# A change to a kernel

A Trainium2 kernel in Tile. Each change is traced through the code before it is run; then its result is given, and at the end why.

## The inputs

From the reference program:

~~~python
D_MODEL = 1024
BATCH = 1
SEQ = 512
DEPTH = 2
CTX_LEN = 256
GRID_W = 64
HEAD_DIM = 64
N_HEADS_A = 8
N_KV_A = 2
N_HEADS_B = 8
N_KV_B = 2
WINDOW = 128
BLOCK = 128
D_FF = -(-8 * D_MODEL // (3 * 256)) * 256
ROPE_THETA = 10000.0
NORM_EPS = 1e-6
NEG_INF = -1e30
Q_A = N_HEADS_A * HEAD_DIM
KV_A = N_KV_A * HEAD_DIM
Q_B = N_HEADS_B * HEAD_DIM
KV_B = N_KV_B * HEAD_DIM
IN_SIZES = (Q_A, KV_A, KV_A, Q_B, KV_B, KV_B, D_MODEL, D_MODEL)
IN_COLS = Q_A + 2 * KV_A + Q_B + 2 * KV_B + 2 * D_MODEL
ROPE_BASE = 10000.0
RW_HEADS = 4
RW_HEAD_DIM = 64
RW_DIM = RW_HEADS * RW_HEAD_DIM
RW_DECAY_RANK = 32
RW_A_RANK = 32
RW_V_RANK = 32
RW_GATE_RANK = 64
RW_GN_EPS = 64e-5
RW_IN = 3 * RW_DIM + RW_DECAY_RANK + RW_A_RANK + RW_GATE_RANK
RET_HEADS = 4
RET_HEAD_DIM = 64
RET_DIM = RET_HEADS * RET_HEAD_DIM
RET_CHUNK = 128
RET_IN = 4 * RET_DIM
MLA_HEADS = 8
MLA_NOPE = 64
MLA_ROPE = 32
MLA_V = 64
MLA_Q_RANK = 384
MLA_KV_RANK = 256
MLA_DIM = MLA_HEADS * MLA_V
ATTN_BLOCK = 128
def setup_inputs(seed=0):
    out = dict(first_inputs(seed))
    for name, value in second_inputs(seed + 1).items():
        if name != "x":
            out[name + "_2"] = value
    return out
def setup_inputs(seed=0):
    import zlib
    import numpy as np
    out = dict(_drawn_inputs(seed))
    spreads = {}
    factors = {'b_ada': 2.802,
     'norm1_g': 8.0,
     'norm2_g': 4.044,
     'q_norm_g': 8.0,
     'k_norm_g': 8.0,
     'sink_a': 8.0,
     'rw_w2_2': 3.706,
     'rw_a0_2': 3.879,
     'rw_k_k_2': 3.875,
     'rw_gn_w_2': 2.873,
     'rw_gn_b_2': 8.0,
     'rw_v0_2': 200.0,
     'mla_q_norm_2': 7.486,
     'mla_kv_norm_2': 4.463,
     'rw_v1_2': 8.0,
     'rw_v2_2': 8.0}
    for name, (base, spread) in spreads.items():
        noise = np.random.default_rng([zlib.crc32(name.encode()), seed]).standard_normal(out[name].shape)
        drawn = base * np.exp(spread * noise) if base else spread * noise
        out[name] = jnp.asarray(drawn.astype(out[name].dtype))
    for name, factor in factors.items():
        out[name] = (out[name] * factor).astype(out[name].dtype)
    return out
~~~

## The kernel

This version passes the check below. Parts that the changes do not touch are left out, as marked.

~~~python
import itertools
import math
from contextlib import ExitStack
import numpy as np
import concourse.bass as bass
import concourse.tile as tile
from concourse import mybir
F32 = mybir.dt.float32
F32R = mybir.dt.float32r
BF16 = mybir.dt.bfloat16
I32 = mybir.dt.int32
AF = mybir.ActivationFunctionType
ALU = mybir.AluOpType
AX = mybir.AxisListType
PSUM = bass.MemoryType.PSUM
DRAM = bass.MemoryType.DRAM
T = 512
# ... lines 18 to 23 left out
TM_BUFS, QS_BUFS, RAW_BUFS, W_BUFS = 5, 3, 2, 3
# ... lines 25 to 27 left out
BASE = 8
# ... lines 29 to 39 left out
class Kern:
    def __init__(self, tc, d, out, ctx, V):
# ... lines 42 to 46 left out
        self.const = E(tc.tile_pool(name="const", bufs=1))
# ... lines 48 to 83 left out
    def bank(self, tag="b"):
        pool, n = self.banks[tag]
        return self.t(pool, [128, 1024 if tag.isupper() else 512], F32, tag, n)
    def t(self, pool, shape, dt=F32, tag="t", bufs=None):
        self.uid += 1
        return pool.tile(shape, dt, tag=tag, name=f"{tag}_{self.uid}", bufs=bufs)
    def one(self, pool, shape, dt=F32, name="o"):
# ... lines 91 to 97 left out
    def feat(self, pool, kt, keys, dt=F32, name="f"):
        return {k: [self.one(pool, [128, SEGN[k]], dt, name) for _ in range(kt)] for k in keys}
    def load_w(self, ap, pool=None):
        nc = self.nc
        kt = ap.shape[1]
# ... lines 103 to 115 left out
    def mm(self, out, l, r, start, stop):
        self.nc.tensor.matmul(out, l, r, start=start, stop=stop)
# ... lines 118 to 120 left out
        for _ in self.proj_steps(chunks, H, seg, ps):
# ... lines 122 to 169 left out
        for _ in range(3):
# ... lines 171 to 194 left out
    def silu_c(self, sp):
        nc, d, c = self.nc, self.d, self.const
        self.mod = [c.tile([128, 6, KD, 2], F32, name=f"mod{l}") for l in range(2)]
        row = self.one(sp, [4, 512], F32, "crow")
# ... lines 199 to 206 left out
        for i in range(4):
            ps, part = self.bank("p"), slice(512 * i, 512 * i + 512)
# ... lines 209 to 214 left out
    def start(self, sp, X, H):
# ... lines 216 to 218 left out
        def scaled(s, tag):
            nb = s.n // 128
            st, bc = self.bank(tag)[:, :nb], self.bank(tag)[:, :s.n]
# ... lines 222 to 248 left out
        A = self.one(self.const, [128, 2, KD], F32, "A")
# ... lines 250 to 252 left out
        W, ps = {}, {}
# ... lines 254 to 273 left out
        cs = []
        sums = [self.bank("g"), self.bank("g")]
# ... lines 276 to 296 left out
        for k in range(KD):
# ... lines 298 to 305 left out
            nc.vector.scalar_tensor_tensor(A[:, :, k], m[:, 1, k], b1[:, k:k + 1], self.vec[:, g0 + k:g0 + k + 1].to_broadcast([128, 2]),
                                           op0=ALU.add, op1=ALU.mult)
            split(LAT, k)
            for j, o in enumerate(W):
# ... lines 310 to 313 left out
        def context(values):
            norm = scaled(CTX, "g")
            for _ in range(3):
# ... lines 317 to 323 left out
    def ada_tile(self, l, w, k, raw, junk):
# ... lines 325 to 331 left out
        if k == KD - 1:
            b0 = self.V[f"b_ada{l}"] + w * KD
            nv = 1 if l == 1 and w >= 2 else 2
            nc.vector.tensor_tensor(m[:, w, :, :nv], m[:, w, :, :nv],
                                    self.vec[:, b0:b0 + KD].unsqueeze(2).to_broadcast([128, KD, nv]), op=ALU.add)
    def ada_some(self, n):
        nc, d = self.nc, self.d
        for _ in range(min(n, len(self.ada_todo))):
# ... lines 340 to 344 left out
    def mod_cols(self, l, which):
        nc, m = self.nc, self.mod[l]
        g0 = self.V["norm1" if which == 0 else "norm2"] + l * KD
        A = []
        for v in range(1 if l == 1 and which else 2):
            a = self.one(self.const, [128, KD], F32, "A")
            nc.vector.scalar_tensor_tensor(a, m[:, 3 * which + 1, :, v], 1.0, self.vec[:, g0:g0 + KD], op0=ALU.add, op1=ALU.mult)
            A.append(a)
        return A, m[:, 3 * which]
# ... lines 354 to 359 left out
    def rope(self, ps, tab, out, g=None):
# ... lines 361 to 371 left out
    def head_sums(self, st, sq):
        for b in range(sq.shape[1] // 128):
            self.mm(st[:, b, 0:2], sq[:, 128 * b:128 * b + 128], self.bones, True, True)
# ... lines 375 to 382 left out
    def normalised(self, pool, y, sums, nb, rd, out, q):
        nc = self.nc
        ps = self.bank("t")[:2 * nb, :128]
# ... lines 386 to 388 left out
        nc.scalar.copy(rc, ps)
# ... lines 390 to 392 left out
        for z in range(2):
            q.dma_start(out=bc[64 * z:64 * z + 64], in_=rd[z:z + 1].to_broadcast([64, nb, 128]))
# ... lines 395 to 398 left out
    def transposed(self, P, blocks, hi, lo, dst):
        nc = self.nc
        i = 0
        while i < len(blocks):
            left = len(blocks) - i
            most = (left + 1) // 2 if left > 4 else left
            grp = blocks[i:i + 1]
            while len(grp) < most and blocks[i + len(grp)][1] == grp[-1][1] + 1:
                grp.append(blocks[i + len(grp)])
            n = len(grp)
            ps = self.bank("t")
            for m, (c, _) in enumerate(grp):
                self.turn(ps[:, 128 * m:128 * m + 128], P[:, c:c + 128])
            src = ps[:, :128 * n].rearrange("p (a b) -> p a b", b=128)
            h, o = dst(hi, grp[0][1], n), dst(lo, grp[0][1], n)
            nc.scalar.copy(h, src)
            nc.vector.tensor_tensor(o, src, h.bitcast(F32), op=ALU.subtract)
            i += n
    def pv_out(self, ps, y, r0, n):
        nc, y = self.nc, y[r0:r0 + 64]
        nc.scalar.copy(y, ps[64:128, :n])
        nc.vector.tensor_tensor(y, ps[0:64, :n], y, op=ALU.add)
    def attention(self, l, br, pool, qd, kst, V, keep, rq, segs, B):
# ... lines 422 to 427 left out
        lag = PLAG[l]["AB".index(br)]
        steps = [[] for _ in range(sum(lag) + 1)]
        for h in range(8):
# ... lines 431 to 440 left out
            for pair in range(2):
                uses = {kb: [] for kb in range(6)}
                for ii in range(2):
                    i = 2 * pair + ii
                    S = self.bank("S")
                    Q = qs[:, 128 * i:128 * i + 128]
                    if br == "A":
# ... lines 448 to 454 left out
                    if br == "A" and i > 0:
                        masks.append((c0, self.mge))
                    if br == "A" and i < 3:
# ... lines 458 to 460 left out
                    for m, (cc, mk) in enumerate(masks):
# ... lines 462 to 467 left out
                    if br == "A":
# ... lines 469 to 471 left out
                    blocks = [(c0 + 128 * (kb - kb0), kb) for kb in range(kb0, kb1 + 1)] + [(512, 4), (640, 5)]
                    for _, kb in blocks:
                        uses[kb].append(ii)
                    def turned(P=P, blocks=blocks, ii=ii, pair=pair, out=out):
                        if ii == 0:
                            out[pair] = [self.t(pool, [128, 6, 256], F32R, "pt", B["pt"]) for _ in range(2)]
                        self.transposed(P, blocks, *out[pair], lambda t, kb, cnt: t[:, kb:kb + cnt, 128 * ii:128 * ii + 128])
                    steps[lag[0]].append(turned)
                    self.advance(steps)
                def values(pair=pair, uses=uses, h=h, a=a, kv=kv, yt=yt, out=out):
# ... lines 482 to 485 left out
                    for n_, kb in enumerate(order):
# ... lines 487 to 493 left out
            if CTX in segs:
                S = self.bank("S")
                for ii in range(2):
# ... lines 497 to 499 left out
                    if br == "A":
# ... lines 501 to 506 left out
                    if br == "A":
# ... lines 508 to 510 left out
                    def turned(P=P, ii=ii, out=out):
                        if ii == 0:
                            out[2] = [self.t(pool, [128, 6, 256], F32R, "pt", B["pt"]) for _ in range(2)]
# ... lines 514 to 531 left out
        for _ in self.fin:
# ... lines 533 to 539 left out
    def qk_tile(self, l, br, j, st, pool, H, segs, tabs, ptags, w=None, first=None, between=None):
        nc, V = self.nc, self.V
        w = w or self.ahead and self.ahead.pop(0) or self.load_w(self.d[f"wqk{l}"][(0 if br == "A" else 5) + j])
        t = self.t(pool, [128, 768], F32, "k", 2)
        g = None if br == "A" else V["k_norm" if j == 4 else "q_norm"] + 2 * l
        for s in segs:
# ... lines 546 to 553 left out
            if not ptags:
                cp = self.tm(s.n)
                nc.scalar.copy(cp, ps)
                ps = cp
            if br == "B":
                sq = self.t(pool, [128, 512], F32, "sq", 2)[:, :s.n]
                nc.scalar.activation(sq, ps, AF.Square)
                self.pend.append((sq, st[:, (o + s.off) // 128:(o + s.off + s.n) // 128]))
# ... lines 562 to 575 left out
            elif br == "A":
                nc.scalar.copy(dst, ps)
# ... lines 578 to 580 left out
    def mean_squares(self):
        sq, st = self.pend.pop(0)
        pst = self.bank("l")[:, :sq.shape[1] // 64].rearrange("p (b c) -> p b c", c=2)
        self.head_sums(pst, sq)
        self.nc.vector.tensor_scalar(st, pst, 1.0 / 64, EPS, op0=ALU.mult, op1=ALU.add)
    def k_proj(self, l, br, pool, sp, H, segs, tabs, ptags, B, w=None, first=None, between=None):
        nc = self.nc
        st = self.sml(12).rearrange("p (b c) -> p b c", c=2) if br == "B" else None
        k = yield from self.qk_tile(l, br, 4, st, sp, H, segs, tabs, ptags, w, first, between)
        if br == "B":
            while self.pend:
                self.mean_squares()
            r = self.rsqrt(st.rearrange("p b c -> p (b c)"), 12)
            for o, n in ((0, T), (T, C)):
                bc = self.bank("l")[:, :n]
                for b in range(n // 128):
                    for hh in range(2):
                        c = 2 * (o // 128 + b) + hh
                        self.mm(bc[64 * hh:64 * hh + 64, 128 * b:128 * b + 128], r[:, c:c + 1].to_broadcast([128, 64]),
# ... lines 600 to 605 left out
        for j in range(2):
            st = self.t(pool, [128, 2, 768], F32R, "kst", B["kst"])
            for z, src in enumerate((hi, lo)):
                for y in range(2):
                    nc.sync.dma_start(out=st[64 * y:64 * y + 64, z].bitcast(F32), in_=src[64 * j:64 * j + 64].bitcast(F32))
            out.append(st)
        return out
    def q_proj(self, l, br, pool, sp, H, segs, tabs, qd, ptags, norm=None, ws=None, first=None):
# ... lines 614 to 616 left out
        if br == "B":
            st = self.one(pool, [128, nb, 8], F32, "stB")
        for j in range(4):
            q = yield from self.qk_tile(l, br, j, st[:, :, 2 * j:2 * j + 2] if br == "B" else None, sp, H, segs, tabs, ptags,
# ... lines 621 to 624 left out
            if br == "A":
# ... lines 626 to 628 left out
            else:
                nc.scalar.copy(hi, q)
# ... lines 631 to 635 left out
            if l == 0 and br == "A":
                self.ada_some(1)
        if br == "A":
# ... lines 639 to 641 left out
        r = self.rsqrt(st.rearrange("p b c -> p (b c)"), nb * 8)
# ... lines 643 to 645 left out
    def tok_proj(self, ps, ws, H, s, b):
        i = 0
        for c in range(2):
            hi = ws[c][0].rearrange("p (a b) n -> p a (b n)", b=2)
            lo = ws[c][1].rearrange("p (a b) n -> p a (b n)", b=2)
            for kk in range(4):
                kt = 4 * c + kk
                xh, xl = (X[s][kt][:, 128 * b:128 * b + 128] for X in H)
# ... lines 654 to 657 left out
    def v_proj(self, l, pool, H, tag="t"):
# ... lines 659 to 661 left out
        for tb in range(6):
# ... lines 663 to 667 left out
            src = ps.rearrange("p (h d) -> p h d", d=64)
            nc.scalar.copy(v[:, :, 0:64], src)
            nc.vector.tensor_tensor(v[:, :, 64:128], src, v[:, :, 0:64].bitcast(F32), op=ALU.subtract)
            Vt.append(v)
        return Vt
    def gates(self, l, sp, H, segs, keep):
        nc = self.nc
        tot = keep.shape[3]
        for n in range(KD):
            for g in range(2):
                w = self.load_w(self.d[f"wg{l}"][n, g])
                st = self.t(sp, [128, 768], F32, "qs", QS_BUFS) if l == 0 else self.t(sp, [128, tot], F32, "gst", 3)
                big = None if self.filling else self.bank("S")
                for s in segs:
# ... lines 682 to 684 left out
                    nc.scalar.activation(st[:, o:o + s.n], ps, AF.Tanh, scale=0.5)
                nc.sync.dma_start(out=keep[n, g], in_=st)
# ... lines 687 to 719 left out
    def residual(self, wd, nkt, a, x, gcol, plan, done, norm=None, pre=None):
        nc = self.nc
        es = ExitStack()
        for ns, segs in plan:
# ... lines 724 to 731 left out
            for i, s in enumerate(segs):
                late = sum(n < KD - W_BUFS for n in ns) if i and len(ns) > 1 else 0
                for j, n in enumerate(ns[late:] + ns[:late]):
# ... lines 735 to 756 left out
    def ffn(self, wgu, wd, H, x, gcol, segs, start, last, parts, done, ada=0, scales=None, norm=None, after=None, pre=None, angles=False):
# ... lines 758 to 760 left out
        for pi, nf in enumerate(parts):
            with ExitStack() as es:
# ... lines 763 to 766 left out
                if pi == 0:
                    todo = start + todo[1 + max((f for f, _ in start), default=-1):]
                for i, (f, sg) in enumerate(todo):
# ... lines 770 to 811 left out
    def block1(self):
# ... lines 813 to 815 left out
        for l in range(2):
# ... lines 817 to 819 left out
            B = dict(kst=3 + l, pt=4, P=3, qst=2, yt=2)
            es_a, es_ps, es_p = (ExitStack() for _ in range(3))
# ... lines 822 to 828 left out
            tabs = [self.one(sp, [128, T], F32, "rope") for _ in range(2)]
# ... lines 830 to 834 left out
            if l == 0:
                self.psum(es_s, p=5, g=3)
                pre = self.pool(es_s, "pre", "right")
                with ExitStack() as es:
                    qs = [self.t(sp, [128, 768], F32, "qs", QS_BUFS) for _ in range(3)]
# ... lines 840 to 845 left out
                kA = self.run(self.k_proj(0, "A", kq, sp, H, segs, tabs, True, B, W[4], first[4], context(gen)))
                self.run(self.q_proj(0, "A", None, sp, H, segs, tabs, qd[0], True, None, W, first))
# ... lines 848 to 850 left out
            if l == 1:
                norm = self.mod_norm(X, accs, CTX, A, sh, H, "l", "t")
                self.run(self.q_proj(l, "A", None, sp, H, segs, tabs, qd[0], True, norm))
                kA = self.run(self.k_proj(l, "A", kp, sp, H, [LAT, CTX], tabs, True, B))
# ... lines 855 to 871 left out
            self.attention(l, "A", ap, qd[0], kA, VA, y[0], None, segs, B)
# ... lines 873 to 886 left out
            if l == 0:
# ... lines 888 to 891 left out
                X["ctx"] = [self.one(xcp, [128, C], F32, "xc") for _ in range(KD)]
# ... lines 893 to 897 left out
                for h in H:
                    h["ctx"] = [self.one(hp, [128, C], F32R, "hc") for _ in range(KD)]
# ... lines 900 to 914 left out
            A, sh = self.mod_cols(l, 1)
            self.residual(lambda n, k0, kn: d[f"wo{l}"][n][:, k0:k0 + kn], KD, H, X, self.gate_cols(l, 0),
                          self.plan(segs, [s0, s1], 5), done, self.mod_norm(X, accs, s0, A, sh, H, "b", "b"),
                          lambda: self.ahead.extend(self.load_w(d[f"wgu{l}"][0, i]) for i in range(2)))
            norm = self.mod_norm(X, accs, s1, A, sh, H, "b", "b")
            start = [(0, [s0]), (1, [s0, s1]), (0, [s1])]
            gt = lambda: self.gate_cols(l, 1)
            if l == 0:
                def after():
                    nonlocal A, sh
                    A, sh = self.mod_cols(1, 0)
                    return self.mod_norm(X, accs, LAT, A, sh, H, "b", "b")
# ... lines 927 to 960 left out
    def spread(self, r, tag, out):
        ps = self.bank(tag)
        self.spread_into(r, ps)
        self.nc.scalar.copy(out, ps)
    def spread_into(self, r, ps):
        for b in range(r.shape[1]):
            self.mm(ps[:, 128 * b:128 * b + 128], r[:, b:b + 1].to_broadcast([128, 128]), self.ident, True, True)
    def token_sums(self, accs, tag):
        st = self.bank(tag)
        for i, acc in enumerate(accs):
            for b in range(4):
                self.mm(st[:, 4 * i + b:4 * i + b + 1], acc[:, 128 * b:128 * b + 128], self.ones, True, True)
        return st
# ... lines 974 to 978 left out
    def angle_tables(self, pool, wk):
# ... lines 980 to 982 left out
        nc.sync.dma_start(out=pi_, in_=d["positions"].to_broadcast([128, T]))
# ... lines 984 to 1014 left out
        sn, cs = parts[1], rem
        nc.scalar.activation(cs, r, AF.Abs)
        nc.scalar.activation(sn, r, AF.Sin)
        h = self.vec[:, V + 1:V + 2]
        nc.scalar.activation(cs, cs, AF.Sin, bias=h, scale=-1.0)
        res = []
        for rows, n in ((0, 64), (64, 32)):
            tabs = []
            for src in (cs, sn):
                t = self.one(pool, [128, T], F32, "tab")
                for o in range(0, 128, n):
                    nc.sync.dma_start(out=t[o:o + n], in_=src[rows:rows + n])
# ... lines 1027 to 1029 left out
    def head_rstd(self, sqs, scale, eps, tag, floor=None):
        nc = self.nc
        n = len(sqs)
        pst = self.bank(tag)[:, :8 * n].rearrange("p (j b c) -> p j b c", b=4, c=2)
        for j, sq in enumerate(sqs):
            self.head_sums(pst[:, j], sq)
        v = self.sml(8 * n)
        flat = pst.rearrange("p j b c -> p (j b c)")
# ... lines 1038 to 1043 left out
        for j in range(n):
            ps = self.bank(tag)
            for b in range(4):
                for h in range(2):
                    c = 8 * j + 2 * b + h
                    self.mm(ps[64 * h:64 * h + 64, 128 * b:128 * b + 128], r[:, c:c + 1].to_broadcast([128, 64]), self.ident, True, True)
# ... lines 1050 to 1053 left out
        ps = self.bank(tag or next(self.lb))
# ... lines 1055 to 1071 left out
    def rwkv(self, l, pool, r, k, v, mis, mix, vf, C2):
        nc, V, vec = self.nc, self.V, self.vec
        col = lambda nm, j: vec[:, V[nm] + 2 * l + j:V[nm] + 2 * l + j + 1]
        S = lambda: self.t(pool, [128, T + 1], F32, "s", 8)[:, :T]
        rw2 = C2["rw2"][l]
# ... lines 1077 to 1096 left out
        else:
            ps = self.bank("r")
            for j in range(2):
                self.mm(ps[0:32], C2["v1"][:, j], v[j], j == 0, j == 1)
            lr = S()
            nc.scalar.copy(lr[0:32], ps[0:32])
            hv = self.one(pool, [128, 2], F32, "hv")
            nc.vector.tensor_scalar(hv, vec[:, V["rw_v0"]:V["rw_v0"] + 2], 0.5, None, op0=ALU.mult)
            for j in range(2):
# ... lines 1106 to 1108 left out
                self.mm(ps, C2["v2"][:, 128 * j:128 * j + 128], lr[0:32], True, True)
# ... lines 1110 to 1114 left out
        return [lambda j=j: self.rwkv_pair(l, j, pool, S, col, half, rw2, r[j], k[j], v[j], kkn[j], mis, mix[j], C2) for j in range(2)]
    def rwkv_pair(self, l, j, pool, S, col, half, rw2, r, k, v, kkn, mis, mix, C2):
        nc = self.nc
        v4 = lambda t: t.rearrange("p (u t) -> p u t", t=128)
        v8 = lambda t: t.rearrange("p (c t) -> p c t", t=64)
        js = slice(128 * j, 128 * j + 128)
        hs = [slice(0, 64), slice(64, 128)]
        us = [slice(128 * u, 128 * u + 128) for u in range(4)]
        hu = [(h, u) for u in range(4) for h in range(2)]
        R = lambda: self.bank("r")
        ps = R()
        self.mm(ps, rw2[0:32, js], mis[0:32], True, True)
        lw = S()
        nc.scalar.activation(lw, ps, AF.Tanh, bias=half[:, j:j + 1], scale=0.5)
        nc.vector.tensor_scalar(lw, lw, 1.0, -0.5 * math.exp(-0.5), op0=ALU.add, op1=ALU.mult)
        ps = R()
        self.mm(ps, rw2[32:64, js], mis[32:64], True, True)
        a = S()
        nc.scalar.activation(a, ps, AF.Tanh, bias=half[:, 2 + j:3 + j], scale=0.5)
        nc.vector.tensor_scalar(a, a, 0.5, 0.5, op0=ALU.mult, op1=ALU.add)
        L = S()
        nc.vector.tensor_tensor_scan(L, C2["reset"], lw, 0.0, op0=ALU.mult, op1=ALU.add)
        D = S()
        nc.vector.tensor_tensor(v8(D), v8(L), v8(L)[:, :, 31:32].to_broadcast([128, 8, 64]), op=ALU.subtract)
        Es = self.t(pool, [128, 8], F32, "Es", 2)
        nc.vector.tensor_tensor(Es[:, 0:7], v8(D)[:, 0:7, 63], v8(L)[:, 1:8, 31], op=ALU.add)
        nc.scalar.activation(Es[:, 0:7], Es[:, 0:7], AF.Exp)
        nc.vector.tensor_tensor(lw, D, lw, op=ALU.subtract)
        nc.scalar.activation(lw, lw, AF.Exp)
        nc.scalar.activation(L, D, AF.Exp)
        nc.scalar.activation(D, D, AF.Exp, scale=-1.0)
        e0, e1, em = lw, L, D
        km = S()
        nc.vector.tensor_scalar(km, a, -1.0, col("rw_k_a", j), op0=ALU.add, op1=ALU.mult)
        nc.vector.scalar_tensor_tensor(km, km, 1.0, k, op0=ALU.add, op1=ALU.mult)
        ZR = self.t(pool, [128, 4, 2, 128], F32, "zr", 1)
        nc.vector.scalar_tensor_tensor(ZR[:, :, 0], v4(kkn), -1.0, v4(e0), op0=ALU.mult, op1=ALU.mult)
        nc.gpsimd.tensor_tensor(ZR[:, :, 1], v4(r), v4(e1), op=ALU.mult)
        bt, kt = S(), S()
# ... lines 1154 to 1169 stand in the diff
            for u in range(4):
                self.turn(ps[:, us[u]], src[:, us[u]])
            t = self.t(pool, [128, T], F32, "tok", 3)
            nc.scalar.copy(t, ps)
            tok.append(v4(t))
        VT, BtT, KtT = tok
        BB = [v4(self.t(pool, [128, T], F32, "BB", 2)) for _ in range(2)]
        ps = R()
        for u in range(4):
            self.turn(ps[:, us[u]], ZR[:, u, 0])
        for h in range(2):
# ... lines 1181 to 1187 stand in the diff
        ps = R()
# ... lines 1189 to 1203 stand in the diff
            row, pr = C8("row", 8), C8("pr", 2)
            n = BASE - 1 - m
            nc.vector.stream_shuffle(row[:, :, m + 1:], nb[:, :, m + 1:], [p // BASE * BASE + m for p in range(32)])
# ... lines 1207 to 1214 stand in the diff
            part = lambda t, z: t.rearrange("p e (n z b) -> p e n z b", z=2, b=b)[:, :, :, z]
            pv = lambda p: p.rearrange("p (e n b) -> p e n b", e=4, b=b)
            for h in range(2):
# ... lines 1218 to 1232 stand in the diff
        WU = []
# ... lines 1234 to 1240 stand in the diff
        M, G = S(), S()
        par_of = lambda t, par, nu: t.rearrange("p (u z t) -> p u z t", z=2, t=64)[:, 0:nu, par]
        psg, psm = [R(), R()], [None, None]
        for u in range(4):
            o = slice(64 * u, 64 * u + 64)
            for h in range(2):
                for par in range(2 if u < 3 else 1):
                    rs = hs[par]
                    self.mm(psg[par][hs[h], o], BtT[rs, u, hs[h]], WU[h][rs, u, 64:128], True, False)
                    self.mm(psg[par][hs[h], o], KtT[rs, u, hs[h]], VT[rs, u, hs[h]], False, True)
        es = Es.rearrange("p (u z) -> p u z", z=2)
        for par in range(2):
            nu = 4 - par
            src = v8(psg[par])[:, 0:nu]
            nc.vector.tensor_tensor(par_of(G, par, nu), src, es[:, 0:nu, par].unsqueeze(2).to_broadcast([128, nu, 64]), op=ALU.mult)
        psm = [R(), R()]
        for u in range(4):
            o = slice(64 * u, 64 * u + 64)
            for h in range(2):
                for par in range(2 if u < 3 else 1):
                    rs = hs[par]
                    self.mm(psm[par][hs[h], o], WU[h][rs, u, 0:64], BtT[rs, u, hs[h]], True, True)
        for par in range(2):
            nu = 4 - par
            src = v8(psm[par])[:, 0:nu]
            nc.vector.tensor_tensor(par_of(M, par, nu), src, C2["i2"].unsqueeze(1).to_broadcast([128, nu, 64]), op=ALU.add)
        st = [None, v8(G)[:, 0]]
        Sa = S()
        for c in range(1, 7):
            ps = R()[:, 0:64]
            for h in range(2):
# ... lines 1272 to 1293 stand in the diff
        sq = S()
        nc.scalar.activation(sq, y, AF.Square)
        bc = self.head_rstd([sq], 1.0 / 64, 64e-5, "r")[0]
        nc.vector.scalar_tensor_tensor(y, y, col("rw_gn_w", j), bc, op0=ALU.mult, op1=ALU.mult)
        nc.vector.scalar_tensor_tensor(y, y, col("rw_gn_b", j), bon, op0=ALU.add, op1=ALU.add)
        ps = R()
        self.mm(ps, rw2[64:128, js], mis[64:128], True, True)
        nc.vector.tensor_tensor(y, y, ps, op=ALU.mult)
        nc.sync.dma_start(out=mix, in_=y)
    def ret_inputs(self, l, pools, H, bc, r, tab):
        nc = self.nc
        qk = [None] * 4
        for i, j in enumerate((0, 2, 1, 3)):
# ... lines 1307 to 1329 left out
    def mla_inputs(self, l, pool, H, bc, tab, dst, acc, bl):
# ... lines 1331 to 1339 left out
        def latents(nm, j0, n):
            g0 = self.V[f"mla_{nm}_norm"] + n * l
            hi, lo = [], []
            for j in range(n):
# ... lines 1344 to 1347 left out
                a, b = (self.t(pool, [128, T], F32R, "lat", 8) for _ in range(2))
# ... lines 1349 to 1399 left out
    def retention(self, l, pool, src, mix):
        nc = self.nc
        qk, vs, gs = src
        tags = itertools.cycle("llm")
        for p in range(2):
# ... lines 1405 to 1408 left out
            for j in range(4):
                n = T - 128 * j
                ts = []
                for h in range(2):
                    hs = slice(64 * h, 64 * h + 64)
                    ps = self.bank(next(tags))[:, :n]
                    self.mm(ps, k[hs, 128 * j:128 * j + 128], q[hs, 128 * j:], True, True)
# ... lines 1416 to 1420 left out
            y, sq = (self.t(pool, [128, T], F32, "ry", 2) for _ in range(2))
            nc.scalar.copy(y, pso)
# ... lines 1423 to 1427 left out
    def mla(self, l, pool, slots, src, mix):
# ... lines 1429 to 1433 left out
        steps = [[] for _ in range(sum(MLAG) + 1)]
        for h in range(8):
            if h % 2 == 0:
                vf = self.t(pool, [128, 4, 2, 64], F32, "vf", 1)
                nc.sync.dma_start(out=vf, in_=src["v"][:, :, 64 * h:64 * h + 128].rearrange("b p (h d) -> p b h d", d=64))
                Vt = self.t(pool, [128, 4, 2, 128], F32R, "mv", 2)
                nc.scalar.copy(Vt[:, :, :, 0:64], vf)
# ... lines 1441 to 1444 left out
            for nm in "qk":
                f = next(ring["f"])[0:96]
                if nm == "q":
                    nc.sync.dma_start(out=f, in_=src["q"][h])
                else:
                    nc.sync.dma_start(out=f[0:64], in_=src["k"][h])
                    nc.sync.dma_start(out=f[64:96], in_=src["kr"])
                a, b = (self.t(pool, [128, T], F32R, "qk96", 8)[0:96] for _ in range(2))
                nc.scalar.copy(a, f)
# ... lines 1454 to 1457 left out
            for pair in range(2):
                for ii in range(2):
# ... lines 1460 to 1462 left out
                    qs = slice(128 * i, 128 * i + 128)
# ... lines 1464 to 1470 left out
                    def turned(P=P, i=i, ii=ii, pair=pair, out=out):
                        if ii == 0:
                            out[pair] = [self.t(pool, [128, 4, 256], F32R, "mpt", 4) for _ in range(2)]
# ... lines 1474 to 1497 left out
        for _ in self.fin:
            pass
    def block2(self):
        nc, d = self.nc, self.d
        X, H, accs, es_H = self.X, self.H2, self.acc2, self.es_H
        vec, V = self.vec, self.V
        gcols = lambda nm, l: vec[:, V[nm] + KD * l:V[nm] + KD * l + KD]
        es2 = ExitStack()
        cp = self.pool(es2, "c2")
        C2 = {}
        C2["rw2"] = [self.one(cp, [128, 256], F32, "rw2") for _ in range(2)]
        for l in range(2):
            nc.sync.dma_start(out=C2["rw2"][l], in_=d["rw2"][l])
        C2["v1"] = self.one(cp, [128, 2, 32], F32, "v1")
        nc.sync.dma_start(out=C2["v1"], in_=d["rwv1"])
        C2["v2"] = self.one(cp, [32, 256], F32, "v2")
# ... lines 1514 to 1526 stand in the diff
        vf = self.dram.tile([2, 128, T], F32, name="vfirst")
        tab_r, tab_m = self.tabs2
        for l in range(2):
            DT = lambda nm, shape: self.dram.tile(shape, F32, name=f"{nm}{l}")
            mixd = DT("mix", [KD, 128, T])
            sm = dict(q=DT("mlaq", [8, 96, T]), k=DT("mlak", [8, 64, T]), kr=DT("mlakr", [32, T]), v=DT("mlav", [4, 128, T]))
            with ExitStack() as es:
                es_l = ExitStack()
                self.psum(es, r=4)
                self.psum(es_l, "right", l=2, b=2)
                rp = self.pool(es, "rw")
                bc, slots = X["lat"][7], X["lat"][:7]
                ahead = [self.w2proj(l, 6, H)]
                st = self.token_sums(accs, "r")
                rs = self.inv_sqrt(st[:, 0:4], 1.0 / 1024)
                if l == 0:
                    s2 = self.sml(4)
                    nc.vector.tensor_tensor(s2, st[:, 4:8], rs, op=ALU.mult)
                    nc.vector.tensor_tensor(s2, s2, rs, op=ALU.mult)
                    r2 = self.inv_sqrt(s2, 1.0 / 1024)
                    r1, rs = rs, self.one(self.const, [128, 4], F32, "rst")
                    nc.vector.tensor_tensor(rs, r1, r2, op=ALU.mult)
                ahead += [self.w2proj(l, j, H) for j in (2, 3)]
                self.spread(rs, "r", bc)
                r, k, v, mis = self.rw_inputs(l, rp, H, bc, slots, ahead)
                self.stream = "R"
                for pair in self.rwkv(l, rp, r, k, v, mis, mixd, vf, C2):
                    pair()
                self.stream = "L"
                es_r, es_mix, es_ps = (ExitStack() for _ in range(3))
                rps = [self.pool(es_r, "ret0", "right")]
                self.lo = "vector"
                inputs = self.ret_inputs(l, rps, H, bc, rs, tab_r)
# ... lines 1560 to 1566 left out
            with ExitStack() as es:
                self.stream = "A"
# ... lines 1569 to 1575 left out
            self.stream = "A"
# ... lines 1577 to 1619 left out
            else:
# ... lines 1621 to 1629 left out
                def final(s):
                    st, nb = self.bank(), s.n // 128
                    for b in range(nb):
                        o = slice(128 * b, 128 * b + 128)
                        self.mm(st[:, b:b + 1], s.acc({"lat": self.acc})[:, o], self.ones, True, False)
                        self.mm(st[:, b:b + 1], last[s][:, o], self.ones, False, True)
                    v, r = self.sml(nb), self.sml(nb)
                    nc.vector.tensor_scalar(v, st[:, :nb], 1.0 / 1024, EPS, op0=ALU.mult, op1=ALU.add)
# ... lines 1638 to 1649 left out
                for _ in final(HALVES[1]):
# ... lines 1651 to 1665 left out
def constants():
    rows = T // 64
    row = np.repeat(np.arange(rows, dtype=np.float32), 64)
    col = np.tile(np.arange(64, dtype=np.float32), rows)
    inv = (np.float32(10000.0) ** (-np.arange(0, 32, 2, dtype=np.float32) / np.float32(32))).astype(np.float32)
# ... lines 1671 to 1673 left out
    for p in range(128):
        dd = p % 64
        ax, half, j = dd // 32, (dd % 32) // 16, dd % 16
        rope[p, 0] = cos[:, ax, j]
        rope[p, 1] = sin[:, ax, j] * (1 if half else -1)
    cf = np.zeros((128, 139), np.float32)
    cf[:, 0:128] = np.eye(128)
    cf[:, 128] = 1
    cf[0:64, 129] = 1
    cf[64:128, 130] = 1
    cf[:, 131:139] = -0.5
    i, j = np.arange(128)[:, None], np.arange(128)[None, :]
    cm = np.zeros((128, 256), np.float32)
# ... lines 1687 to 1696 stand in the diff
    dec = np.where(df[:, None, :] >= 0, np.exp(lg[None, :, None] * np.maximum(df, 0)[:, None, :]), 0.0) / 8.0
    inv32 = (10000.0 ** (-np.arange(0, 64, 2, dtype=np.float32) / 64.0)).astype(np.float32)
    inv16 = (10000.0 ** (-np.arange(0, 32, 2, dtype=np.float32) / 32.0)).astype(np.float32)
    inv = np.zeros((128, 2), np.float32)
    inv[0:64, 0] = np.concatenate([-inv32[:16], inv32[:16], -inv32[16:], inv32[16:]])
    inv[64:96, 0] = np.concatenate([-inv16, inv16])
    inv[:, 1] = math.pi / 2
    return dict(rope=rope, cf=cf, cm=cm, m2=m2, dec=np.ascontiguousarray(dec.astype(np.float32)), inv=inv)
def cols(a, kt):
    return np.asarray(a).reshape(kt, 128).T
def wtiles(w):
    K, N = w.shape
    return np.ascontiguousarray(w.reshape(K // 128, 128, N // 128, 128).transpose(2, 1, 0, 3))
# ... lines 1710 to 1712 left out
def pack(I):
# ... lines 1714 to 1722 left out
    half = np.concatenate([np.arange(16, 32), np.arange(0, 16), np.arange(48, 64), np.arange(32, 48)])
    add("b_ada0", cols(I["b_ada"][0], 48))
    add("b_ada1", cols(I["b_ada"][1], 48))
    for nm in ("norm1", "norm2"):
        add(nm, np.concatenate([cols(I[nm + "_g"][l], KD) for l in range(2)], axis=1))
    for nm in ("q_norm", "k_norm"):
        g = I[nm + "_g"]
        add(nm, np.stack([np.tile(v, 2) for l in range(2) for v in (g[l], g[l][half])], axis=1))
# ... lines 1731 to 1737 left out
    for l in range(2):
        wi = I["w_in"][l]
        out[f"wqk{l}"] = np.concatenate([wtiles(wi[:, 0:640]), wtiles(wi[:, 768:1408])])
        wv = np.concatenate([wi[:, 640:768], wi[:, 1408:1536]], axis=1)
# ... lines 1742 to 1745 left out
        out[f"wp{l}"] = np.concatenate([wtiles(I["w_proj_a"][l]), wtiles(I["w_proj_b"][l])], axis=2)
# ... lines 1747 to 1751 left out
    for nm in ("attn_norm", "ffn_norm"):
        add(nm, np.concatenate([cols(J[nm][l], KD) for l in range(2)], axis=1))
    add("final2", cols(J["final_norm"], KD))
    add("rw_mu", np.concatenate([cols(J["rw_mu"][l], 7) for l in range(2)], axis=1))
    for nm in ("rw_w0", "rw_a0", "rw_k_k", "rw_k_a", "rw_r_k", "rw_gn_w", "rw_gn_b"):
        add(nm, np.concatenate([cols(J[nm][l].reshape(-1), 2) for l in range(2)], axis=1))
    add("rw_v0", cols(J["rw_v0"][0], 2))
    add("mla_q_norm", np.concatenate([cols(J["mla_q_norm"][l], 3) for l in range(2)], axis=1))
    add("mla_kv_norm", np.concatenate([cols(J["mla_kv_norm"][l], 2) for l in range(2)], axis=1))
    out["positions"] = np.ascontiguousarray(J["positions"])
    out["rw2"] = np.ascontiguousarray(np.concatenate([J["rw_w2"], J["rw_a2"], J["rw_g2"]], axis=1))
    out["rwv1"] = np.ascontiguousarray(J["rw_v1"][0].reshape(2, 128, 32).transpose(1, 0, 2))
    out["rwv2"] = np.ascontiguousarray(J["rw_v2"][0])
    order = np.concatenate([np.arange(0, 16), np.arange(32, 48), np.arange(16, 32), np.arange(48, 64)])
    order = np.concatenate([64 * h + order for h in range(4)])
    for l in range(2):
# ... lines 1768 to 1770 left out
        out[f"w2in{l}"] = np.concatenate([
            wtiles(wi[:, :896]), wtiles(ret[:, 0:256][:, order]), wtiles(ret[:, 256:512][:, order]), wtiles(ret[:, 768:1024]),
            wtiles(wi[:, 1920:2560]), wtiles(np.concatenate([kr] * 4, axis=1))])
# ... lines 1774 to 1783 left out
        out[f"w2out{l}"] = wtiles(np.concatenate([wo[:256], wo[512:]]))
# ... lines 1785 to 1789 left out
    out["vec"] = np.ascontiguousarray(np.concatenate(vec, axis=1))
# ... lines 1791 to 1806 left out
~~~

## The check

Each version is built for the chip and then run in the instruction-level simulator with its race detector on. The run must end, and the outputs must be finite and agree with the reference within bounds. A version can fail by a data race, a semaphore race, a deadlock, NaN or inf, wrong values, a read of memory that it has not written, or a refusal by the build. The simulator fills memory that was never written with NaN and refuses most reads of bytes that still belong to an earlier tile. Tile gives a tile its slot at its first write; tiles of one tag take their slots in the order in which the code first writes them, while other ready work may be reordered; a deadlock over slots is found when the kernel is built.

## Change 1, to the kernel above

~~~diff
--- before.py
+++ after.py
@@ -1154,16 +1154,20 @@
         nc.gpsimd.tensor_tensor(a, a, kkn, op=ALU.mult)
         nc.vector.tensor_tensor(bt, a, em, op=ALU.mult)
         nc.vector.tensor_tensor(kt, km, em, op=ALU.mult)
-        AB = {}
-        for u in range(4):
+        AB = [self.t(pool, [128, 4, 4, 64], F32, "A", 2) for _ in range(2)]
+        for w in range(2):
             ps = [R(), R()]
-            for src, o in ((bt, 0), (kt, 256)):
-                for h in range(2):
-                    self.mm(ps[h][:, o:o + 256], src[hs[h], us[u]], ZR[hs[h], u].rearrange("p z t -> p (z t)"), True, True)
+            for u in (0, 1):
+                for z, src in enumerate((bt, kt)):
+                    o = 256 * u + 128 * z
+                    for par in range(2):
+                        for h in range(2):
+                            c = slice(128 * (2 * w + u) + 64 * par, 128 * (2 * w + u) + 64 * par + 64)
+                            self.mm(ps[h][hs[par], o:o + 128], src[hs[h], c], ZR[hs[h], 2 * w + u, :, hs[par]], True, True)
             for h in range(2):
-                AB[h, u] = self.t(pool, [128, T], F32, "A", 8)
-                z2 = lambda t: t.rearrange("p (z t) -> p z t", z=2)
-                nc.vector.tensor_tensor(z2(AB[h, u]), z2(ps[h]), C2["m4"].unsqueeze(1).to_broadcast([128, 2, 256]), op=ALU.mult)
+                g4 = lambda t: t.rearrange("p (g t) -> p g t", t=128)
+                nc.vector.tensor_tensor(AB[h][:, 2 * w:2 * w + 2].rearrange("p u (z y) t -> p (u z) (y t)", z=2), g4(ps[h]),
+                                        C2["m4"].unsqueeze(1).to_broadcast([128, 4, 128]), op=ALU.mult)
         tok = []
         for src in (v, bt, kt):
             ps = R()
@@ -1181,7 +1185,8 @@
             nc.scalar.copy(BB[h][:, :, 0:64], v4(ps)[:, :, hs[h]])
         ps = R()
         for h, u in hu:
-            self.mm(v4(ps)[:, u, hs[h]], AB[h, u][:, 256:384], VT[:, u, hs[h]], True, True)
+            for rs in hs:
+                self.mm(v4(ps)[rs, u, hs[h]], AB[h][rs, u, 2], VT[rs, u, hs[h]], True, True)
         for h in range(2):
             nc.scalar.copy(BB[h][:, :, 64:128], v4(ps)[:, :, hs[h]])
         nc.vector.scalar_tensor_tensor(km, r, col("rw_r_k", j), km, op0=ALU.mult, op1=ALU.mult)
@@ -1189,15 +1194,15 @@
         self.mm(ps, C2["bd"], km, True, True)
         bon = self.t(pool, [128, T], F32, "bon", 1)
         nc.vector.tensor_tensor(bon, ps, v, op=ALU.mult)
-        X4 = lambda tag, n: self.t(pool, [128, 4, 128], F32, tag, n)
+        X4 = lambda tag, n: self.t(pool, [128, 4, 64], F32, tag, n)
         C8 = lambda tag, n: self.t(pool, [128, 8, BASE], F32, tag, n)
         xs, xts = [X4("x", 4) for _ in range(2)], [X4("x", 4) for _ in range(2)]
         blocks = lambda t: t.rearrange("p u (n i) -> p u n i", i=BASE)
         nb, xb = C8("nb", 1), C8("xb", 1)
+        same = C2["same"].unsqueeze(1).to_broadcast([128, 4, 64])
         for h in range(2):
             xt = xts[h]
-            for u in range(4):
-                nc.gpsimd.tensor_tensor(xt[:, u], AB[h, u][:, 0:128], C2["same"], op=ALU.mult)
+            nc.gpsimd.tensor_tensor(xt, AB[h][:, :, 0], same, op=ALU.mult)
             nc.vector.tensor_reduce(nb[:, 4 * h:4 * h + 4], xt.rearrange("p u (n i) -> p u i n", i=BASE), axis=AX.X, op=ALU.add)
         nc.gpsimd.tensor_copy(xb, C2["eye"].unsqueeze(1).to_broadcast([128, 8, BASE]))
         for m in range(BASE - 1):
@@ -1207,8 +1212,8 @@
             nc.vector.tensor_tensor(pr[:, :, m + 1:], row[:, :, m + 1:], xb[:, :, m:m + 1].to_broadcast([128, 8, n]), op=ALU.mult)
             nc.vector.tensor_tensor(xb[:, :, m + 1:], xb[:, :, m + 1:], pr[:, :, m + 1:], op=ALU.add)
         for h in range(2):
-            nc.vector.tensor_tensor(blocks(xts[h]), xb[:, 4 * h:4 * h + 4].unsqueeze(2).to_broadcast([128, 4, 128 // BASE, BASE]),
-                                    blocks(C2["same"].unsqueeze(1).to_broadcast([128, 4, 128])), op=ALU.mult)
+            nc.vector.tensor_tensor(blocks(xts[h]), xb[:, 4 * h:4 * h + 4].unsqueeze(2).to_broadcast([128, 4, 64 // BASE, BASE]),
+                                    blocks(same), op=ALU.mult)
             nc.vector.transpose(out=xs[h], in_=xts[h])
         for lev in range(BASE.bit_length() - 1, 6):
             b = 1 << lev
@@ -1218,15 +1223,17 @@
                 xt, x = xts[h], xs[h]
                 tt = X4("tt", 2)
                 nc.gpsimd.memset(tt, 0.0)
-                ps = R()[:, :256]
+                ps = R()[:, :128]
                 for u in range(4):
-                    self.mm(ps[:, 64 * u:64 * u + 64], AB[h, u][:, 0:128], part(x, 0)[:, u], True, True)
+                    for rs in hs:
+                        self.mm(ps[rs, 32 * u:32 * u + 32], AB[h][rs, u, 0], part(x, 0)[rs, u], True, True)
                 nc.vector.tensor_tensor(part(tt, 0), pv(ps),
-                                        C2["lev"][:, lev - BASE.bit_length() + 1].rearrange("p (n b) -> p n b", b=b).unsqueeze(1).to_broadcast([128, 4, 64 // b, b]),
+                                        C2["lev"][:, lev - BASE.bit_length() + 1].rearrange("p (n b) -> p n b", b=b).unsqueeze(1).to_broadcast([128, 4, 32 // b, b]),
                                         op=ALU.mult)
-                ps = R()[:, :256]
+                ps = R()[:, :128]
                 for u in range(4):
-                    self.mm(ps[:, 64 * u:64 * u + 64], tt[:, u], part(xt, 1)[:, u], True, True)
+                    for rs in hs:
+                        self.mm(ps[rs, 32 * u:32 * u + 32], tt[rs, u], part(xt, 1)[rs, u], True, True)
                 nc.vector.tensor_tensor(part(xt, 1), part(xt, 1), pv(ps), op=ALU.add)
                 if lev < 5:
                     nc.vector.transpose(out=x, in_=xt)
@@ -1234,7 +1241,8 @@
         for h in range(2):
             ps = R()
             for u in range(4):
-                self.mm(ps[:, us[u]], xts[h][:, u], BB[h][:, u], True, True)
+                for rs in hs:
+                    self.mm(ps[rs, us[u]], xts[h][rs, u], BB[h][rs, u], True, True)
             t = S()
             nc.scalar.copy(t, ps)
             WU.append(v4(t))
@@ -1272,22 +1280,28 @@
                 self.mm(ps[hs[h]], v8(M)[hs[h], c], st[c][hs[h]], True, True)
             nc.vector.scalar_tensor_tensor(v8(Sa)[:, c], ps, Es[:, c:c + 1], v8(G)[:, c], op0=ALU.mult, op1=ALU.add)
             st.append(v8(Sa)[:, c])
-        ps = R()
+        ps = [R(), R()]
         for h, u in hu:
-            self.mm(ps[hs[h], us[u]], WU[h][:, u, 0:64], AB[h, u][:, 128:256], True, True)
+            for par in range(2):
+                rs = hs[par]
+                self.mm(ps[par][hs[h], 64 * u:64 * u + 64], WU[h][rs, u, 0:64], AB[h][rs, u, 1], True, True)
         RP = S()
-        nc.vector.tensor_tensor(v4(RP), v4(ps), ZR[:, :, 1], op=ALU.add)
-        psy = R()
-        for u in range(4):
+        for par in range(2):
+            nc.vector.tensor_tensor(par_of(RP, par, 4), v8(ps[par])[:, 0:4], ZR[:, :, 1, hs[par]], op=ALU.add)
+        psy, pst = [R(), R()], R()
+        for h, u in hu:
+            for z in range(2):
+                for par in range(2):
+                    rs, l_ = hs[par], (WU[h][hs[par], u, 64:128], VT[hs[par], u, hs[h]])[z]
+                    self.mm(psy[par][hs[h], 64 * u:64 * u + 64], l_, AB[h][rs, u, 1 + 2 * z], z == 0, z == 1)
+        for c in range(1, 8):
+            cs = slice(64 * c, 64 * c + 64)
             for h in range(2):
-                self.mm(psy[hs[h], us[u]], WU[h][:, u, 64:128], AB[h, u][:, 128:256], True, False)
-                self.mm(psy[hs[h], us[u]], VT[:, u, hs[h]], AB[h, u][:, 384:512], False, False)
-                for c in (2 * u, 2 * u + 1):
-                    if c:
-                        cs = slice(64 * c, 64 * c + 64)
-                        self.mm(psy[hs[h], cs], st[c][hs[h]], RP[hs[h], cs], False, c % 2 == 1)
+                self.mm(pst[hs[h], cs], st[c][hs[h]], RP[hs[h], cs], True, True)
         y = S()
-        nc.scalar.copy(y, psy)
+        for par in range(2):
+            nc.scalar.copy(par_of(y, par, 4), v8(psy[par])[:, 0:4])
+        nc.vector.tensor_tensor(y[:, 64:], y[:, 64:], pst[:, 64:], op=ALU.add)
         ps = R()
         self.mm(ps, C2["bdm"], y, True, True)
         nc.vector.tensor_tensor(y, y, ps, op=ALU.subtract)
@@ -1514,13 +1528,13 @@
         nc.sync.dma_start(out=C2["v2"], in_=d["rwv2"])
         m = self.one(cp, [128, d["m2"].shape[1]], F32, "m2")
         nc.sync.dma_start(out=m, in_=d["m2"])
-        C2["m4"] = m[:, 0:256]
-        C2["same"] = m[:, 256:384]
-        C2["i2"] = m[:, 384:448]
-        C2["bd"] = m[:, 448:576]
-        C2["bdm"] = m[:, 576:704]
-        C2["eye"] = m[:, 704:704 + BASE]
-        C2["lev"] = m[:, 704 + BASE:].rearrange("p (a b) -> p a b", b=64)
+        C2["m4"] = m[:, 0:128]
+        C2["same"] = m[:, 128:192]
+        C2["i2"] = m[:, 192:256]
+        C2["bd"] = m[:, 256:384]
+        C2["bdm"] = m[:, 384:512]
+        C2["eye"] = m[:, 512:512 + BASE]
+        C2["lev"] = m[:, 512 + BASE:].rearrange("p (a b) -> p a b", b=32)
         C2["reset"] = self.one(cp, [128, T], F32, "reset")
         nc.gpsimd.memset(C2["reset"], 1.0)
         nc.gpsimd.memset(C2["reset"].rearrange("p (c t) -> p c t", t=64)[:, :, 0], 0.0)
@@ -1687,10 +1701,9 @@
     cm[:, 0:128] = np.where(j >= i, 0, -1e30)
     cm[:, 128:256] = np.where(j <= i, 0, -1e30)
     same = (i // 64) == (j // 64)
-    strict, incl = same & (i < j), same & (i <= j)
-    e = np.arange(64)[None, :]
-    levels = [i // b == 2 * (e // b) + 1 for b in (2, 4, 8, 16, 32) if b >= BASE]
-    m2 = np.concatenate([strict, incl, i // BASE == j // BASE, np.concatenate([np.eye(64)] * 2), same, same / 64.0,
+    own, e = i % 64, np.arange(64)[None, :]
+    levels = [own // b == 2 * (e[:, :32] // b) + 1 for b in (2, 4, 8, 16, 32) if b >= BASE]
+    m2 = np.concatenate([own < e, own <= e, own // BASE == e // BASE, np.concatenate([np.eye(64)] * 2), same, same / 64.0,
                          i % BASE == np.arange(BASE)[None, :], *levels], axis=1).astype(np.float32)
     lg = np.log(1.0 - 2.0 ** (-5.0 - np.arange(4)))
     df = np.arange(T)[None, :] - np.arange(128)[:, None]
~~~

### Trace

1. Hunks in order.
- AB: the eight `[128, T]` tiles become two `[128,4,4,64]` tiles (tag "A", 2 slots). The matmuls write `ps[h][hs[par], o:o+128]`.
- BB values: split by `rs`, both halves go into one `ps` bank.
- X4: width goes from 128 to 64, `same` is broadcast, and there is one GpSimd product per h.
- `blocks` product: `64 // BASE` blocks.
- Level loop: `ps` becomes `[:, :128]`, matmuls are split by `rs`, and `lev` is 32 wide.
- WU: split by `rs` into one bank.
- RP and y: banks `ps[par]`, `psy[par]` and a new `pst`, followed by an add.
- C2 offsets and `m2` constants shrink.

2. Constants. The widths are `own < e` 64, `own <= e` 64, same-8 64, eye 64, `same` 128, `same/64` 128, eye8 8, and levels for b = 8, 16, 32 at 3×32. The offsets are 0:128, 128:192, 192:256, 256:384, 384:512, 512:520, 520:616. These match the C2 slices, and `b=32` gives three levels, indexed `lev - 4 + 1` = 0..2.

3. AB production. For w=0, u=0, z=0, par=0, h=0: `c` = 0:64, lhsT is `bt[0:64, 0:64]`, rhs is `ZR[0:64, 0, :, 0:64]` (2×64), and the output is `ps[0][0:64, 0:128]`. For w=1, u=1, z=1, par=1, h=1: `c` = 448:512, `o` = 384, and the output is `ps[1][64:128, 384:512]`.
- The row tile follows h and the bank follows h, so each bank receives one row tile only.
- The bank columns are ordered (u, src, y, t). The rearrange `(u z) (y t)` puts AB index at 2·src+y: 0 = bt·kk strict, 1 = bt·r inclusive, 2 = kt·kk strict, 3 = kt·r inclusive.
- The old column ranges 0:128, 128:256, 256:384 and 384:512 map to these indices in the same order. Both w halves are written before any read.

4. Base inverse and levels, as values.
- `xt` = A strict masked to 8-blocks, now indexed by own column. The reduce over n=8 gives the same `nb`.
- The 32×32 DVE transpose on `[128, 4·64]` transposes each block in place. For par=1, partitions 64–95 hold their diagonal block at columns 0:32 and partitions 96–127 at columns 32:64, the same as par=0. While lev<5 the blocks are at most 32 wide, so the result is correct.
- `part(x, 0)` on 64 columns gives 32/b groups of b, which is 32 columns and matches `32*u:32*u+32`.
- The mask `own // b == 2*(e // b)+1` selects the odd row block under each even column block.
The arithmetic is preserved.

5. RP and y, as values.
- `ps[par][hs[h], 64u:64u+64]` is chunk 2u+par. `par_of(RP, par, 4)` places it at columns 128u+64par, matching `ZR[:, :, 1, hs[par]]`.
- Do two accumulation groups clear each other in `psy[par]`? For each (h,u), z=0 starts and z=1 stops before the next (h,u) starts. `first_mm` clears bits and leaves data, so finished groups survive.
- `pst` columns 64:512 are written for c=1..7 on both partition halves, and only `pst[:, 64:]` is read.
- Slots: tag "r" has 4. `ps[0]` and `ps[1]` are released by the RP adds, which need nothing later. `psy[0]`, `psy[1]` and `pst` make three live tiles, and the `psy` copies do not wait on `pst`. No cycle forms.
- `y` is fully written by the two `par_of` copies before the add.

6. Row tiles against banks. The Trainium skill, "PSUM — Partial Sum Buffer", quotes AWS that different row tiles cannot access one PSUM bank at the same time and that software must synchronise them. The collision it measured was in one bank × quadrant. The Trainium skill, "TensorE: Matmul & The Clock Gate", states that matmuls in distinct row groups run concurrently a few ns apart, ordered only in start and end. Tile gives two TensorE instructions that write one tile queue order only, so it adds no wait between them. The question for each bank is whether it takes writes from both row tile 0 and row tile 64.
- AB banks: one row tile each (step 3).
- `ps[par]` and `psy[par]`: the row tile is `rs = hs[par]`, one per bank.
- BB values: `self.mm(v4(ps)[rs, u, hs[h]], AB[h][rs, u, 2], VT[rs, u, hs[h]], True, True)`. With rs=0:64 the tile is (0,0), and the next matmul with rs=64:128 is tile (64,64). Both write the same bank back to back with no wait.
- The level matmuls, the WU matmuls and `pst[hs[h], cs]` have the same shape.

7. Do these pairs collide? In every pair the output partitions equal the input partitions. Row tile 0 writes quadrants 0–1 and row tile 64 writes quadrants 2–3, so no bank × quadrant is shared. The PSUM page gives bank × quadrant as the unit of collision and of the zero region, and it measured different quadrants of one bank running clean for engine pairs. It does not record a measurement for two row tiles on different quadrants, and the AWS sentence is worded per bank.
- The evidence from the code is the unchanged line `self.mm(ps[hs[h]], v8(M)[hs[h], c], st[c][hs[h]], True, True)`. It issues the pair (0,0) then (64,64) into one bank with K=64 and M=64, and it passed the check.
- The removed `psy[hs[h], cs]` state matmuls were row-tiled by h into one bank in the same way.
- Where row tile and output quadrant are independent (`psg[par]`, `psm[par]`, new `ps[par]`, `psy[par]`), the banks are split by row tile. Moving the state term to `pst` keeps rows hs[h] off quadrants written from rows hs[par].
The disjoint quadrants close this.

8. Operand legality.
- lhsT and rhs start on the same partition in every new matmul.
- The strided moving operands `ZR[.., :, hs[par]]` and `part(x,0)[rs,u]` stay within a partition row.
- Each DVE op has at most one PSUM input. The SBUF pairs start at partition 0.
- GpSimd touches only SBUF (`AB`, `same`).
- `nc.vector.transpose` takes a 3-D `[128,4,64]` operand, and 64 is a multiple of 32.
- SBUF shrinks: "A" goes from 16 KiB to 8 KiB per partition.
- Tag "A" has 2 slots. The second `rwkv_pair` waits for the first pair's last `psy` matmuls, which need nothing from the second pair.
- Tag "s" is allocated the same number of times as before.

9. Stale PSUM reads.
- Level banks: columns 0:128 are written on all 128 partitions by the two `rs` halves.
- The WU and BB banks are written over 512 columns.
- `v8(ps[par])[:, 0:4]` reads columns 0:256, written for both h.
- The copies to `BB[h][:, :, 0:64]` and `BB[h][:, :, 64:128]` are unchanged.

10. Weighing. Values, shapes, slots and accumulation flags all close. The riskiest new access is the back-to-back pair in `self.mm(ps[rs, us[u]], xts[h][rs, u], BB[h][rs, u], True, True)` and its siblings, where two row tiles write one bank. The output slice `ps[rs, ...]` keeps them on disjoint quadrants. If a fault appears, it would be a bank conflict there. The forecast is a pass.

Verdict before the run: it passes the check (chance of passing: 77 in 100).

### Result

The version passed the check. It also gave the right result on a Trainium2 chip.

## Why change 1 passed

A near version failed with a data race:

~~~text
PsumBankConflict: PSUM bank conflict (core 0): PE WRITE(r_3436_18741) and the earlier PE WRITE(r_3436_18741) both use PSUM bank 3, partitions 0-31, and nothing orders them: the earlier instruction is PE instruction #11315 and engine PE is only synchronized with PE instructions through #11309. PSUM collision: two Tensor Engine matmuls from different row tiles (stationary operands at SBUF partitions 0 and 64, tiling mode 64x64) write the same PSUM bank quadrant (partitions 0-63 and 0-63) without ordering. The PE array runs different row tiles of one tiling mode concurrently; on trn2 this is NRT error 1004 (PSUM_COLLISION) at 4 or more fp32 columns per matmul and silently wrong sums at 1-2 colu [cut]
~~~

From that version to this one:

~~~diff
--- before.py
+++ after.py
@@ -1281,24 +1281,26 @@
             nc.vector.scalar_tensor_tensor(v8(Sa)[:, c], ps, Es[:, c:c + 1], v8(G)[:, c], op0=ALU.mult, op1=ALU.add)
             st.append(v8(Sa)[:, c])
-        ps = R()
-        for c in range(8):
-            rs, u, cs = hs[c % 2], c // 2, slice(64 * c, 64 * c + 64)
+        ps = [R(), R()]
+        for h, u in hu:
+            for par in range(2):
+                rs = hs[par]
+                self.mm(ps[par][hs[h], 64 * u:64 * u + 64], WU[h][rs, u, 0:64], AB[h][rs, u, 1], True, True)
+        RP = S()
+        for par in range(2):
+            nc.vector.tensor_tensor(par_of(RP, par, 4), v8(ps[par])[:, 0:4], ZR[:, :, 1, hs[par]], op=ALU.add)
+        psy, pst = [R(), R()], R()
+        for h, u in hu:
+            for z in range(2):
+                for par in range(2):
+                    rs, l_ = hs[par], (WU[h][hs[par], u, 64:128], VT[hs[par], u, hs[h]])[z]
+                    self.mm(psy[par][hs[h], 64 * u:64 * u + 64], l_, AB[h][rs, u, 1 + 2 * z], z == 0, z == 1)
+        for c in range(1, 8):
+            cs = slice(64 * c, 64 * c + 64)
             for h in range(2):
-                self.mm(ps[hs[h], cs], WU[h][rs, u, 0:64], AB[h][rs, u, 1], True, True)
-        RP = S()
-        nc.vector.tensor_tensor(v4(RP), v4(ps), ZR[:, :, 1], op=ALU.add)
-        psy = [R(), R()]
-        for c in range(8):
-            rs, u, cs = hs[c % 2], c // 2, slice(64 * c, 64 * c + 64)
-            for h in range(2):
-                self.mm(psy[h][hs[h], cs], WU[h][rs, u, 64:128], AB[h][rs, u, 1], True, False)
-            for h in range(2):
-                self.mm(psy[h][hs[h], cs], VT[rs, u, hs[h]], AB[h][rs, u, 3], False, c == 0)
-            for h in range(2):
-                if c:
-                    self.mm(psy[h][hs[h], cs], st[c][hs[h]], RP[hs[h], cs], False, True)
+                self.mm(pst[hs[h], cs], st[c][hs[h]], RP[hs[h], cs], True, True)
         y = S()
-        nc.scalar.copy(y[hs[0]], psy[0][hs[0]])
-        nc.vector.tensor_copy(y[hs[1]], psy[1][hs[1]])
+        for par in range(2):
+            nc.scalar.copy(par_of(y, par, 4), v8(psy[par])[:, 0:4])
+        nc.vector.tensor_tensor(y[:, 64:], y[:, 64:], pst[:, 64:], op=ALU.add)
         ps = R()
         self.mm(ps, C2["bdm"], y, True, True)
~~~

The change cuts the K=128 matmuls into K=64 halves, so stationary operands now start at partition 0 or 64. The deciding rule is in the message and in the Trainium skill, "PSUM — Partial Sum Buffer": two row tiles of one tiling mode must not write one bank × quadrant unordered.

The weak place is RP and y, where rows follow chunk parity and output partitions follow the head. The near version wrote one bank: `self.mm(ps[hs[h], cs], WU[h][rs, u, 0:64], ...)` with `rs = hs[c % 2]`. For h=0, c=0 uses rows at 0 and c=1 uses rows at 64, both onto partitions 0-63, 64 columns each. That fits the message (one tile `r_3436_18741`, operands at 0 and 64) and is likely the pair, being first in program order. Its `psy[h]` banks mix row tiles in the same way.

Here `ps = [R(), R()]` and `psy, pst = [R(), R()], R()` index banks by `par`, one row tile each. The state term, on rows `hs[h]`, goes to `pst[hs[h], cs]`.

Where both row tiles share a bank (`pst`, WU, levels, BB values), the output partitions equal the operand partitions, so the quadrants are disjoint. The page's AWS quote is worded per bank and the message per quadrant. The chip run of this version gave the right result.

The trace in hindsight. Steps 6 and 7 decided it: one row tile per bank for `ps[par]` and `psy[par]`, the state term moved to `pst`, and disjoint quadrants elsewhere. Step 7 leaned on an unchanged passing line for two row tiles on different quadrants of one bank. The message words the conflict per quadrant, and the chip run was right for these 64×64 pairs; other tilings were not run. Step 10 named the WU pair as riskiest, while the near version failed at the RP/y banks. Step 4 assumed the blockwise behaviour of `nc.vector.transpose` on the 64-wide tile, which the correct values support.

To carry over. When a K=128 matmul is split into K=64 halves, list for each PSUM bank the start partition of every stationary operand against the quadrants it writes. Where the two follow different indices, check that the bank is chosen by the row index.
